# A change to a kernel

A Trainium2 kernel in raw Bass. Each change is traced through the code before it is run; then its result is given, and at the end why.

## The inputs

From the reference program:

~~~python
D_MODEL = 1024
BATCH = 1
SEQ = 512
DEPTH = 2
GRID_W = 64
MIX_WIDTH = 2 * D_MODEL
FOURIER_WIDTH = MIX_WIDTH // 2
N_FOURIER_GROUPS = 4
FOURIER_GROUP = FOURIER_WIDTH // N_FOURIER_GROUPS
ATTN_WIDTH = MIX_WIDTH - FOURIER_WIDTH
HEAD_DIM = 128
N_Q_HEADS = ATTN_WIDTH // HEAD_DIM
N_KV_HEADS = 2
Q_PER_KV = N_Q_HEADS // N_KV_HEADS
KV_WIDTH = N_KV_HEADS * HEAD_DIM
Q_BLOCK = 128
ROPE_THETA = 10000.0
ROPE_AXIS_DIM = HEAD_DIM // 2
RNN_WIDTH = MIX_WIDTH
N_RNN_BLOCKS = 16
RNN_BLOCK = RNN_WIDTH // N_RNN_BLOCKS
CONV_WIDTH = 4
CONV_LEFT = 2
RG_LRU_C = 8.0
NORM_EPS = 1e-6
EVEN_IN_WIDTH = 2 * FOURIER_WIDTH + ATTN_WIDTH + 2 * KV_WIDTH + ATTN_WIDTH
EVEN_SPLITS = (FOURIER_WIDTH,
               2 * FOURIER_WIDTH,
               2 * FOURIER_WIDTH + ATTN_WIDTH,
               2 * FOURIER_WIDTH + ATTN_WIDTH + KV_WIDTH,
               2 * FOURIER_WIDTH + ATTN_WIDTH + 2 * KV_WIDTH)
DEPTH_2 = 1
CHUNK = 64
EPS = 1e-6
GDN_HEADS = 8
GDN_DK = 128
def setup_inputs(seed=0):
    out = dict(first_inputs(seed))
    for name, value in second_inputs(seed + 1).items():
        if name != "x":
            out[name + "_2"] = value
    return out
def setup_inputs(seed=0):
    import zlib
    import numpy as np
    out = dict(_drawn_inputs(seed))
    spreads = {}
    factors = {'q_gain': 8.0,
     'k_gain': 4.675,
     'gate_a_b': 8.0,
     'gate_x_b': 5.785,
     'gdn_out_norm_w_2': 3.96,
     'hgrn_out_norm_w_2': 2.722,
     'norm_xattn_w_2': 5.196,
     'norm_mem_w_2': 5.15,
     'router_group_b_2': 64.0,
     'router_expert_b_2': 30.743,
     'final_norm_w_2': 7.628,
     'norm_ffn_w_2': 8.0}
    for name, (base, spread) in spreads.items():
        noise = np.random.default_rng([zlib.crc32(name.encode()), seed]).standard_normal(out[name].shape)
        drawn = base * np.exp(spread * noise) if base else spread * noise
        out[name] = jnp.asarray(drawn.astype(out[name].dtype))
    for name, factor in factors.items():
        out[name] = (out[name] * factor).astype(out[name].dtype)
    return out
~~~

## The kernel

This version passes the check below. Parts that the changes do not touch are left out, as marked.

~~~python
from contextlib import ExitStack
import numpy as np
import concourse.bass as bass
from concourse import mybir
F32 = mybir.dt.float32
F32R = mybir.dt.float32r
I32 = mybir.dt.int32
U32 = mybir.dt.uint32
ACT = mybir.ActivationFunctionType
ALU = mybir.AluOpType
AX = mybir.AxisListType
P = 128
SEQ = 512
NT = SEQ // P
D = 1024
KD = D // P
HD = 128
EPS = 1e-6
BIG = 1e30
GROUPS, GROUP = 4, 256
NQ, NKV = 8, 2
# ... lines 22 to 24 left out
HEADS = 8
QC = 64
MEM = 256
XH, XD = 4, 256
# ... lines 29 to 58 left out
    col = (s % grid_w).astype(np.float32)[:, None] * inv[None, :]
# ... lines 60 to 83 left out
def build(nc, io):
    ctx = ExitStack()
    sems = {}
    REUSED = {
# ... lines 88 to 140 left out
        "e_in4": ("x_in3", 48),
        "mem_in": ("gain_in", 32),
# ... lines 143 to 149 stand in the diff
        "hnT_pe": ("g_kvT", 2 * HEADS),
        "rt_taken": ("g_ready", 1),
# ... lines 152 to 163 left out
    def after(name, n):
        return sem(name), (REUSED[name][1] + n if name in REUSED else n)
    def sem(name):
        if name in REUSED:
            name = REUSED[name][0]
        if name not in sems:
            sems[name] = ctx.enter_context(nc.semaphore(name))
        return sems[name]
# ... lines 172 to 186 left out
    def view(name, region, shape, dtype=F32, at=0):
        return nc.alloc_sbuf_tensor_at(name, shape, dtype, offset=regions + region * REG + at)
# ... lines 189 to 191 left out
    m_hgrn, m_before, ones, iota = (masks[:, k] for k in (9, 10, 11, 12))
# ... lines 193 to 201 left out
    psum = [ctx.enter_context(nc.psum_tensor(f"bank{b}", [P, 512], F32)) for b in range(8)]
# ... lines 203 to 211 left out
    units, panels = [], []
# ... lines 213 to 255 left out
    odd_in, odd_out = io["odd_w_in"][0], io["odd_w_out"][0]
# ... lines 257 to 259 left out
    pn = {}
# ... lines 261 to 288 left out
    resid = view("resid", 0, [P, NT, D])
# ... lines 290 to 292 left out
    normed = {"even": xs, "odd": view("xs_odd", 4, [P, NT, D]), "final": view("xs_final", 7, [P, NT, D]), "x": xs, "ffn": xs, "last": xs}
# ... lines 294 to 307 left out
    q_tok, kv_tok = view("q_tok", 3, [P, NT, NQ * HD]), view("kv_tok", 4, [P, NT, 2 * NKV * HD])
    agate = view("agate", 7, [P, NQ, SEQ])
    qkT = view("qkT", 1, [P, NQ + NKV, SEQ])
    rot1 = view("rot1", 4, [P, NQ, HD], at=8192)
    rot2 = view("rot2", 4, [P, NQ, HD], at=12288)
# ... lines 313 to 316 left out
    mixa_hi, mixa_lo = view("mixa_hi", 3, [P, NQ, SEQ], F32R), view("mixa_lo", 7, [P, NQ, SEQ], F32R)
# ... lines 318 to 321 left out
    rr = view("rr", 3, [P, 8, SEQ])
    ri = view("ri", 4, [P, 8, SEQ])
# ... lines 324 to 329 stand in the diff
    wab_lo = view("wab_lo", 0, [P, KD, 2 * HEADS], F32R, at=2048)
    ab_rows = view("ab_rows", 0, [2 * HEADS, SEQ], at=4096)
# ... lines 332 to 343 left out
    og = view("og", 3, [P, NT, D])
# ... lines 345 to 351 left out
    hv = view("hv", 4, [P, NT, D])
    hexp = view("hexp", 5, [P, HEADS, SEQ])
    hcum = view("hcum", 6, [P, HEADS, SEQ])
    hkd = view("hkd", 6, [P, HEADS, NT, P])
# ... lines 356 to 383 left out
    before = scratch("before", [P, NT + 1, NE])
# ... lines 385 to 423 left out
    SS, RS, DECAY, HALF, LBC, OML, ST, SUMS = 0, 4, 8, 40, 72, 80, 96, 136
    T0, T1, T2, T3 = 200, 232, 264, 296
    ABC, GG, BETA, NBETA, CUM, ECUM, EREST, SB, ELAST, PICK, DEC8 = 328, 392, 424, 456, 488, 520, 552, 584, 616, 648, 712
    qk_gain = small[:, ABC:ABC + 2 * HD].rearrange("p (k d) -> p k d", d=HD)
    def col(c, n=1):
        return small[:, c:c + n]
# ... lines 430 to 439 left out
        def wait(self):
            self.eng.wait_ge(self.sem, self.n)
        def link(self, ins):
            self(ins)
            self.wait()
# ... lines 445 to 463 left out
    rows_at, feat_at = {}, {}
    r = f = 0
    for name, tiles, features in (("even", NT, KD), ("odd", NT, KD), ("final", NT, 0), ("mix", NT, KD), ("mem", MEM // P, KD),
                                  ("x", NT, KD), ("ffn", NT, 0), ("last", NT, 0)):
        rows_at[name], feat_at[name] = r, f
# ... lines 469 to 477 stand in the diff
        if name == "mem":
            return psum[base + f // 2][:, (f % 2) * MEM:(f % 2) * MEM + MEM]
# ... lines 480 to 485 left out
    def _(sp):
        x_rows = io["x"][0].rearrange("(t p) d -> p t d", p=P)
        def x_tiles(ts):
            for t in ts:
                sp.dma_start(resid[:, t], x_rows[:, t]).then_inc(sem(f"x_in{t}"), 16)
# ... lines 491 to 545 left out
        for t in range(NT):
            sp.wait_ge(sem("norm_rows"), at_row("last", t))
            sp.dma_start(out[:, t], resid[:, t]).then_inc(sem("out_saved"), 16)
# ... lines 549 to 552 left out
    def _(pool):
        def load(dst, src, name):
            pool.dma_start(dst, src).then_inc(sem(name), 16)
        def rows(r, k, src):
# ... lines 557 to 589 left out
        pool.wait_ge(sem("norm_rows"), at_row("odd", NT - 1))
        load(r_dram.rearrange("(t p) d -> p t d", p=P), resid[:], "resid_out")
# ... lines 592 to 601 left out
                gate_weights(blk + 2)
        pool.wait_ge(sem("rg_prod"), RB)
# ... lines 604 to 610 stand in the diff
        pool.wait_ge(*after("h_saved", 16))
        load(w_ab[:], w2[:, AB:AB + 2 * HEADS].rearrange("(k p) n -> p k n", p=P), "w_ab_in")
# ... lines 613 to 618 left out
        def part(e, dst, level):
            return pool.tensor_tensor(dst, gs[e][2][:], m_level[level].unsqueeze(1).to_broadcast([P, 2, P]), ALU.mult)
        for n in range(0, 2 * HEADS, 4):
            for e in range(4):
                pool.wait_ge(sem("g_M"), 2 * (n + e) + 2)
                part(e, nm16[e][:, 1], 0).then_inc(sem("g_M16"), 1)
            for e in range(4):
# ... lines 626 to 631 left out
                part(e, gs[e][0][:], 1).then_inc(sem("g_M32"), 1)
            for e in range(4):
                pool.wait_ge(*after("g_intra", n + e + 1))
                part(e, gs[e][1][:], 2).then_inc(sem("g_M64"), 1)
            for e in range(4):
                pool.wait_ge(sem("g_R4pe"), n + e + 1)
                part(e, nm16[e][:, 0], 3).then_inc(sem("g_M128"), 1)
# ... lines 639 to 642 left out
        last = panels[pn["br_b"][-1]]
        pool.wait_ge(sem("panel_done"), last["done"] + last["nj"])
# ... lines 645 to 651 left out
        pool.wait_ge(sem("norm_rows"), at_row("ffn", NT - 1))
# ... lines 653 to 664 left out
        def scatter(b):
            pool.wait_ge(sem("y_out"), 2 * b + 2)
            if b == NE - 1:
                pool.wait_ge(*after("y_part", 1))
# ... lines 669 to 692 left out
    def _(pe):
        stage_n = [0]
        def stage(wait=True):
            stage_n[0] += 1
            if wait:
                together(pe, stage_n[0])
# ... lines 699 to 722 left out
                    mm.then_inc(sem("panel_done"), 1)
            if not last_unit and pan["nj"] - 1 in js:
                mm.then_inc(sem("unit_used"), 1)
        def banks_free(p):
            if p >= 2:
                old = panels[p - 2]
                pe.wait_ge(sem("evac_act" if old["evac"] == "A" else "evac_dve"), old["at"] + old["nj"])
# ... lines 730 to 734 left out
        def turn(name, t, fs):
            pe.wait_ge(sem("norm_rows"), at_row(name, t))
# ... lines 737 to 740 left out
        def norm(name, after_panels=None):
# ... lines 742 to 745 left out
            for half, p in enumerate(after_panels):
                pe.wait_ge(sem("evac_dve"), panels[p]["at"] + panels[p]["nj"])
# ... lines 748 to 766 left out
        stage(wait=False)
# ... lines 768 to 808 left out
        stage(wait=False)
        pe.wait_ge(sem("y_mix"), 4)
        pe.wait_ge(sem("y_odd"), 4)
        gemm(pn["f_gate"][0:1], hT, True)
        pe.wait_ge(sem("y_mix"), KD)
# ... lines 814 to 823 left out
        stage(wait=False)
# ... lines 825 to 827 left out
        stage(wait=False)
# ... lines 829 to 841 left out
        stage(wait=False)
# ... lines 843 to 862 left out
        def mix(k):
# ... lines 864 to 886 left out
        stage(wait=False)
# ... lines 888 to 890 left out
        stage(wait=False)
        norm("odd", pn["even_out"])
        stage(wait=False)
        def tall(p, act_in):
            old = panels[p - 2]
            pe.wait_ge(sem("evac_act" if old["evac"] == "A" else "evac_dve"), old["at"] + old["nj"])
# ... lines 897 to 906 left out
                mm.then_inc(sem("panel_done"), 1)
        def gates(blk):
            src = panels[pn["xr"][blk // 2]]
            pe.wait_ge(sem("evac_dve"), src["at"] + blk % 2 + 1)
# ... lines 911 to 923 left out
        stage(wait=False)
# ... lines 925 to 944 left out
                    mm.then_inc(sem("panel_done"), 1)
# ... lines 946 to 956 left out
        stage(wait=False)
        for j in (2, 3):
            pe.wait_ge(sem("evac_dve"), panels[pn["odd_out"][1]]["evac_at"][j])
# ... lines 960 to 989 left out
        def two(e, b, at, f, inc=None):
# ... lines 991 to 994 left out
        def two_T(e, b, at, f, inc=None):
# ... lines 996 to 1037 left out
        stage(wait=False)
        last = panels[pn["qkv2"][-2]]
        pe.wait_ge(sem("evac_dve"), last["at"] + last["nj"])
        grams(0, (2,))
        others(0, (0, 1))
        last = panels[pn["qkv2"][-1]]
        pe.wait_ge(sem("evac_dve"), last["at"] + last["nj"])
# ... lines 1045 to 1141 left out
        stage(wait=False)
# ... lines 1143 to 1145 left out
        last = panels[pn["i"][-1]]
        pe.wait_ge(sem("evac_act"), last["at"] + last["nj"])
        for h in range(HEADS):
            pe.wait_ge(*after("h_kd", h + 1))
# ... lines 1150 to 1172 stand in the diff
                if h % 4 == 0 and t >= 2:
                    pe.wait_ge(*after("hs_o", 2 * (t - 2) + h // 4 + 1))
                pe.wait_ge(*after("hs_S", HEADS * 2 * t + h + 1))
                for s in range(2):
                    r = slice(s * QC, s * QC + QC)
                    pe.matmul(bk[r, cs], hqT[:, h, t * P + s * QC:t * P + s * QC + QC], hstate[(2 * t + s) % 3][:, h],
                              start=True, stop=False, skip_group_check=True)
                mm = pe.matmul(bk[:, cs], hintra[:, t, h], hv[:, t, h * P:h * P + P], start=False, stop=True,
# ... lines 1181 to 1186 stand in the diff
        stage(wait=False)
        def merged_in(k):
# ... lines 1189 to 1192 left out
        stage(wait=False)
        banks_free(pn["mix_out"][1])
        gemm_unit(pn["mix_out"][1], 0, merged_in, False)
        last = panels[pn["mix_out"][0]]
        pe.wait_ge(sem("evac_dve"), last["at"] + last["nj"])
        for t in range(MEM // P):
            pe.wait_ge(sem("norm_rows"), at_row("mem", t))
# ... lines 1200 to 1242 left out
        last = panels[pn["xq"][0]]
# ... lines 1244 to 1247 left out
        stage(wait=False)
# ... lines 1249 to 1266 left out
        stage(wait=False)
        gemm_unit(pn["xo"][0], 1, attended, False)
        gemm(pn["xo"][1:2], attended, False)
        stage(wait=False)
        first = 4 * (pn["xo"][0] % 2)
        def turn_ffn(t, fs):
            pe.wait_ge(sem("norm_rows"), at_row("ffn", t))
# ... lines 1274 to 1277 left out
        for half, p in enumerate(pn["xo"]):
            pe.wait_ge(sem("evac_dve"), panels[p]["at"] + panels[p]["nj"])
# ... lines 1280 to 1297 left out
        def rows_T(b, first=False):
# ... lines 1299 to 1301 left out
            for f in range(KD):
                rows = xg[:, 512 * (f // 4) + f % 4:512 * (f // 4) + 512:4]
# ... lines 1304 to 1309 left out
        def gate_up(b, first=False):
            if not first:
                pe.wait_ge(sem("gu_out"), 2 * b)
            for u in range(4):
# ... lines 1314 to 1316 left out
                for k in range(4):
                    f = 4 * (u % 2) + k
                    rows = bT[:, f].rearrange("p s r -> p (s r)")
# ... lines 1320 to 1377 left out
    def _(act):
        stage_n = [0]
        next_hi = [0]
        def stage(wait=True):
            stage_n[0] += 1
            act.activation(mark_a[0:1, 0:1], mark_a[0:1, 1:2], ACT.Copy).then_inc(sem("act_stage"), 1)
            if wait:
                together(act, stage_n[0])
        def hi_to(m_end):
            while next_hi[0] < min(m_end, len(split_of)):
                m = next_hi[0]
                n = split_of[m]
                raw_arrived(act, n)
                if m >= SPL and m not in apart:
                    act.wait_ge(sem(unit_free[m - SPL][0]), unit_free[m - SPL][1])
                act.activation(split_to(m)[0][:], raw[n % RAW][:], ACT.Copy).then_inc(sem("hi_done"), 1)
                next_hi[0] += 1
# ... lines 1395 to 1408 left out
                act.wait_ge(sem("panel_done"), panels[p]["done_at"][j])
# ... lines 1410 to 1414 left out
        def square(name, src, t):
            act.activation((mem_xs if name == "mem" else normed[name])[:, t], src[:, t], ACT.Square,
                           accum_out=col(SS + t)).then_inc(sem("norm_ss"), 1)
        def root(name, t):
            act.wait_ge(sem("norm_var"), at_row(name, t))
            act.activation(col(RS + t), col(SS + t), ACT.Sqrt).then_inc(sem("norm_std"), 1)
        def norm_rows(name, src, tiles=range(NT), added=None):
            for t in tiles:
                if added:
                    act.wait_ge(sem("evac_dve"), panels[added]["evac_at"][t])
                square(name, src, t)
                root(name, t)
        def norm_T(name, g, hi, nt=NT):
            for f in range(KD):
                act.wait_ge(sem("norm_T"), feat_at[name] + (f | 1 if name == "mem" else f) + 1)
                bank = norm_bank(name, f)
                act.activation(hi[:, f], bank, ACT.Copy, scale=pcol(g + f)).then_inc(sem("norm_hi"), 1)
# ... lines 1432 to 1442 left out
        stage(wait=False)
# ... lines 1444 to 1453 left out
        stage(wait=False)
        act.wait_ge(sem("lam_abs"), 1)
        act.activation(col(T1, 32), col(T0, 32), ACT.Exp, scale=-1.0).then_inc(sem("lam_exp"), 1)
        act.wait_ge(*after("lb_diff", 1))
        act.activation(col(T3, 8), col(T2, 8), ACT.Sigmoid).then_inc(sem("lb_sig"), 1)
# ... lines 1459 to 1470 left out
        act.activation(col(ST, 40), col(ST, 40), ACT.Sqrt).then_inc(sem("qk_std"), 1)
        gemm(pn["a_gate"], to(lambda x, j: agate[:, 4 * x + j], ACT.Silu), ahead=0)
        stage(wait=False)
        for i in [i for i in range(3 * NT) if i % 3 != 1]:
            act.wait_ge(sem("qkT_done"), i + 1)
            t, hg = i // 3, i % 3
            n = min(4, NQ + NKV - 4 * hg)
            act.activation(qkT[:, 4 * hg:4 * hg + n, t * P:t * P + P],
                           qkT_bank(i)[:, 0:n * P].rearrange("p (h s) -> p h s", s=P), ACT.Copy).then_inc(sem("qkT_act"), 1)
        act.activation(mark_a[0:1, 2:3], mark_a[0:1, 1:2], ACT.Exp)
        stage(wait=False)
        n_i = NQ * NT
# ... lines 1483 to 1492 left out
        for i in range(n_i):
            act.wait_ge(sem("at_max"), i + 1)
            if i >= 4:
# ... lines 1496 to 1507 stand in the diff
        head_hi(NQ - 1)
        stage()
        gemm(pn["even_out"], None, ahead=1)
        stage(wait=False)
        norm_rows("odd", resid, added=pn["even_out"][-1])
        norm_T("odd", G_ODD, hT_hi)
        stage(wait=False)
        def conv_base(i):
            for j in range(2):
# ... lines 1517 to 1519 left out
                act.wait_ge(sem("panel_done"), tall_end(pn["xr"][i], j))
                act.activation(xc[:, f % XC], tall_bank(pn["xr"][i], j)[:], ACT.Identity, scale=pcol(CONV_W + 2 * RB + f),
# ... lines 1522 to 1524 left out
                act.wait_ge(sem("panel_done"), tall_end(pn["r_gate"][i], j))
# ... lines 1526 to 1537 left out
        def tanhs(b):
            if b < 2:
                act.wait_ge(sem("resid_out"), 16)
            for it, c in its_of(b):
                act.wait_ge(sem("gate_sig"), 2 * it + 1)
                act.activation(rt[:, it % 8], rr[:, it % 8], ACT.Tanh, scale=col(HALF + c)).then_inc(sem("rg_tanh"), 1)
        def exps(b):
            for it, c in its_of(b):
                act.wait_ge(sem("rg_tanh"), it + 1)
                act.activation(rr[:, it % 8], rr[:, it % 8], ACT.Exp, scale=col(DECAY + c)).then_inc(sem("rg_a"), 1)
        def roots(b):
            act.wait_ge(sem("rg_floor"), b + 1)
            quad = rt[:, BATCH * b % 8:BATCH * b % 8 + BATCH]
            act.activation(quad, quad, ACT.Sqrt).then_inc(sem("rg_sqrt"), 1)
        def rnn_hi(k):
            act.wait_ge(sem("panel_done"), tall_end(pn["r_gate"][-1]))
# ... lines 1554 to 1556 left out
        for s in range(4):
# ... lines 1558 to 1574 left out
            hi_to(m + 4)
# ... lines 1576 to 1579 left out
            hi_to(m + 5)
            sigmoids(4 * s)
        stage(wait=False)
# ... lines 1583 to 1585 left out
        hi_to(OUT0 + 2)
        rnn_hi(1)
        tanhs(6)
        hi_to(OUT0 + 3)
# ... lines 1590 to 1595 left out
        hi_to(OUT0 + 4)
        exps(7)
        roots(7)
        hi_to(OUT0 + 7)
# ... lines 1600 to 1618 stand in the diff
                act.activation(qkvT[:, f], tall_bank(p, j)[:], ACT.Copy, scale=pcol(CONV2 + 72 + f)).then_inc(sem("conv2_base"), 1)
        def silu2(n):
            done = panels[pn["qkv2"][n]]
            act.wait_ge(sem("evac_dve"), done["at"] + done["nj"])
            pair = qkvT[:, 2 * n:2 * n + 2]
            act.activation(pair, pair, ACT.Silu).then_inc(sem("silu2"), 1)
        def l2_root(a):
            act.wait_ge(*after("l2_var", a + 1))
            act.activation(l2_rows[a][:], l2_rows[a][:], ACT.Sqrt).then_inc(sem("l2_std"), 1)
# ... lines 1628 to 1637 left out
        def gbank(e, b, at=0, n=256):
# ... lines 1639 to 1645 left out
        def decays(n, es, slot, name):
            for e in es:
                act.wait_ge(*after(name, n + e + 1))
                for c in range(2):
                    k = (2 * (e % 2) + c) * HEADS + (n + e) // 2
                    ins = act.activation(gs[e][slot][:, c], gs[e][slot][:, c], ACT.Exp, bias=col((GG if slot == 1 else CUM) + k),
                                         scale=1.0 if slot == 1 else -1.0)
# ... lines 1653 to 1655 left out
        for n in range(3 * HEADS // 2):
# ... lines 1657 to 1673 left out
            if n == 3:
# ... lines 1675 to 1679 left out
                act.activation(col(T3, 8), gdn_par[:, 0], ACT.Exp).then_inc(sem("g_act"), 1)
                act.wait_ge(*after("g_abs", 1))
                act.activation(col(T1, 32), col(T1, 32), ACT.Exp, scale=-1.0).then_inc(sem("g_act"), 1)
# ... lines 1683 to 1701 left out
        stage(wait=False)
# ... lines 1703 to 1737 left out
        for t in range(NT):
            for hg in range(2):
                act.wait_ge(*after("s_ope", 2 * t + hg + 1))
                act.activation(u_tok[:, t, 4 * hg:4 * hg + 4], psum[2 + hg][:].rearrange("p (h d) -> p h d", d=P),
                               ACT.Copy).then_inc(sem("s_o"), 1)
        def branch(b, w_panels):
            act.wait_ge(sem("o_var"), 1 + (1 if b == "b" else 0))
            act.activation(col(ST, 32), col(ST, 32), ACT.Sqrt).then_inc(sem("o_std"), 1)
# ... lines 1746 to 1756 left out
            if b == "b":
                last = panels[w_panels[0]]
                for k in range(2):
                    act.wait_ge(sem("evac_dve"), last["at"] + 4 * k + 4)
# ... lines 1761 to 1765 left out
        def exps(hs):
            for h in hs:
                act.wait_ge(*after("h_q", h + 1))
                act.activation(hexp[:, h], hcum[:, h], ACT.Exp, scale=-1.0).then_inc(sem("h_en"), 1)
# ... lines 1770 to 1777 left out
        for h in H8:
            act.wait_ge(*after("h_cum", h + 1))
            act.activation(hexp[:, h], hcum[:, h], ACT.Exp).then_inc(sem("h_e"), 1)
            act.activation(col(DEC8 + 8 * h, 8), hcum[:, h, QC - 1::QC], ACT.Exp).then_inc(sem("h_dec"), 1)
# ... lines 1782 to 1788 left out
        for h in H8:
            act.wait_ge(sem("h_kdT"), h + 1)
            act.activation(hkd[:, h], psum[h][:].rearrange("p (t d) -> p t d", d=P), ACT.Copy).then_inc(sem("h_kdev"), 1)
        stage()
        for t in range(NT):
            for hg in range(2):
                act.wait_ge(*after("hs_ope", 2 * t + hg + 1))
# ... lines 1796 to 1804 left out
        stage(wait=False)
        hi_to(next_hi[0] + 1)
        last = panels[pn["mix_out"][-1]]
        act.wait_ge(sem("evac_dve"), last["at"] + last["nj"])
# ... lines 1809 to 1814 left out
        n_x = XH * NT
# ... lines 1816 to 1826 left out
        for i in range(n_x):
# ... lines 1828 to 1830 left out
            act.activation(xprobs[i % 4][:], psum[4 + i % 4][:, 0:MEM], ACT.Exp, bias=col(T0 + i), scale=XD ** -0.5,
                           accum_out=col(SUMS + i)).then_inc(sem("xa_exp"), 1)
            if i == 2:
                read(pn["xq"][1], 1, to(lambda x, j: xqT[:, 4 + j]))
                stage(wait=False)
            if i >= 2:
# ... lines 1837 to 1843 stand in the diff
        xhead_hi(XH - 1)
        stage()
# ... lines 1846 to 1852 left out
        stage(wait=False)
        norm_rows("ffn", resid, added=pn["xo"][-1])
# ... lines 1855 to 1954 left out
    def _(dve):
        own = Chain(dve, "dve_own")
        stage_n = [0]
        next_lo = [0]
        def stage(wait=True):
            stage_n[0] += 1
            dve.memset(mark_d[0:1, 0:1], 0.0).then_inc(sem("dve_stage"), 1)
            if wait:
                together(dve, stage_n[0])
# ... lines 1964 to 1987 left out
        def read_one(p, x, j, evac):
            dve.wait_ge(sem("panel_done"), panels[p]["done_at"][j])
            evac(x, j, psum[4 * (p % 2) + j]).then_inc(sem("evac_dve"), 1)
# ... lines 1991 to 1995 left out
        def variance(name, t):
            dve.wait_ge(sem("norm_ss"), at_row(name, t))
            dve.tensor_scalar(col(SS + t), col(SS + t), 1.0 / D, EPS, ALU.mult, ALU.add).then_inc(sem("norm_var"), 1)
        def scale(name, src, t, rows=None, gain=None):
            out = rows if rows is not None else (mem_xs if name == "mem" else normed[name])
            dve.wait_ge(sem("norm_std"), at_row(name, t))
            own.link(dve.reciprocal(col(RS + t), col(RS + t)))
            if gain is None:
                ins = dve.tensor_scalar(out[:, t], src[:, t], col(RS + t), None, ALU.mult)
            else:
                ins = dve.scalar_tensor_tensor(out[:, t], src[:, t], col(RS + t), gain[:], ALU.mult, ALU.mult)
            ins.then_inc(sem("norm_rows"), 1)
        def norm_rows(name, src, tiles=range(NT), add=None, **kw):
            for x, t in enumerate(tiles):
                if add:
                    add(t)
                if x:
                    scale(name, src, tiles[x - 1], **kw)
                variance(name, t)
            scale(name, src, tiles[-1], **kw)
# ... lines 2016 to 2062 left out
        stage(wait=False)
# ... lines 2064 to 2069 left out
        for i in range(KD):
# ... lines 2071 to 2076 left out
            dve.tensor_copy(ymixT[:, i, 0:SEQ:HS], psum[i][:, 0:HS + 1:HS]).then_inc(sem("y_mix"), 1)
        stage(wait=False)
        dve.wait_ge(sem("par_done"), 4)
        dve.scalar_tensor_tensor(col(T0, 32), pcol(LAM, 32), -1.0, pcol(LAM, 32), ALU.mult, ALU.max).then_inc(sem("lam_abs"), 1)
        dve.tensor_tensor(col(T2, 8), pcol(LB, 8), pcol(LB + 8, 8), ALU.subtract).then_inc(sem("lb_diff"), 1)
# ... lines 2082 to 2098 left out
        last = panels[pn["qkv"][-1]]
        dve.wait_ge(sem("evac_act"), last["at"] + last["nj"])
        dve.tensor_scalar(col(ST, 40), col(ST, 40), 1.0 / HD, EPS, ALU.mult, ALU.add).then_inc(sem("qk_var"), 1)
# ... lines 2102 to 2106 left out
        for t in range(NT):
            if t in (1, 2):
                lo_to(next_lo[0] + 1)
            for buf, h0, n, gi in parts:
# ... lines 2111 to 2120 left out
                last = dve.tensor_tensor(x, rot1[:, 0:n], rot2[:, 0:n], ALU.add)
# ... lines 2122 to 2125 left out
        stage(wait=False)
# ... lines 2127 to 2130 left out
        stage(wait=False)
        n_i = NQ * NT
# ... lines 2133 to 2144 left out
        for i in range(n_i):
# ... lines 2146 to 2148 left out
            own.link(dve.reciprocal(col(SUMS + i), col(SUMS + i)))
            dve.tensor_scalar(probs[i % 4][:], probs[i % 4][:], col(SUMS + i), None, ALU.mult).then_inc(sem("at_norm"), 1)
            if i % NT == 3 and i >= NT:
# ... lines 2152 to 2158 stand in the diff
        head_lo(NQ - 1)
        stage()
        gemm(pn["even_out"], add_to(resid), ahead=1, read_last=False)
        stage(wait=False)
        def added(ps):
            return lambda t: read_one(ps[-1], len(ps) - 1, t, add_to(resid))
        norm_rows("odd", resid, add=added(pn["even_out"]))
        norm_T("odd", G_ODD, hT_hi, hT_lo)
        stage(wait=False)
        def conv(i):
            for j in range(2):
# ... lines 2170 to 2172 left out
                dve.wait_ge(sem("panel_done"), tall_end(pn["xr"][i], j))
                def tap(n, dst, src):
                    return dve.scalar_tensor_tensor(x[:, dst], bank[:, src], pcol(CONV_W + n * RB + f), x[:, dst], ALU.mult, ALU.add)
                own.link(tap(0, slice(2, SEQ), slice(0, SEQ - 2)))
                own.link(tap(1, slice(1, SEQ), slice(0, SEQ - 1)))
                tap(3, slice(0, SEQ - 1), slice(1, SEQ)).then_inc(sem("evac_dve"), 1)
# ... lines 2179 to 2221 left out
        stage(wait=False)
# ... lines 2223 to 2240 left out
        dve.wait_ge(sem("resid_back"), 16)
        stage(wait=False)
# ... lines 2243 to 2275 stand in the diff
                f, bank = 2 * n + j, tall_bank(p, j)
                dve.wait_ge(sem("conv2_base"), f + 1)
                dve.wait_ge(sem("panel_done"), tall_end(p, j))
# ... lines 2279 to 2283 left out
                ins.then_inc(sem("evac_dve"), 1)
        def th(c):
            return col(c, 32).rearrange("p (t h) -> p t h", h=HEADS)
        def decays():
# ... lines 2288 to 2291 left out
            dve.scalar_tensor_tensor(col(T1, 32), col(T0, 32), -1.0, col(T0, 32), ALU.mult, ALU.max).then_inc(sem("g_abs"), 1)
            dve.wait_ge(*after("g_act", 3))
            softplus(col(T0, 32), col(T1, 32), col(GG, 32), col(T2, 32), 32)
            own.link(dve.scalar_tensor_tensor(th(GG), th(GG), -1.0, col(T3, 8).unsqueeze(1).to_broadcast([P, NT, HEADS]),
# ... lines 2296 to 2298 left out
        def l2_variance(a):
            dve.wait_ge(*after("l2_ss", a + 1))
            dve.tensor_scalar(l2_rows[a][:], psum[a][0:HEADS], EPS, (float(HD), 1.0)[a], ALU.add, ALU.mult).then_inc(sem("l2_var"), 1)
        def l2_inverse(a):
            dve.wait_ge(*after("l2_std", a + 1))
            dve.reciprocal(l2_rows[a][:], l2_rows[a][:]).then_inc(sem("l2_inv"), 1)
# ... lines 2305 to 2312 left out
        def gbank(e, b, at=0):
# ... lines 2314 to 2372 left out
        stage(wait=False)
# ... lines 2374 to 2414 left out
        for t in range(NT):
            s_in, s_out = gstate[t % 2], gstate[(t + 1) % 2]
            for hg in range(2):
                hs = slice(4 * hg, 4 * hg + 4)
                if t:
                    dve.wait_ge(*after("s_ws", 2 * (t - 1) + hg + 1))
                    dve.wait_ge(*after("s_ds", 2 * (t - 1) + hg + 1))
# ... lines 2422 to 2425 left out
            if t < NT - 1:
# ... lines 2427 to 2430 left out
                for hg in range(2):
                    hs = slice(4 * hg, 4 * hg + 4)
                    dve.wait_ge(*after("s_ds", 2 * t + hg + 1))
# ... lines 2434 to 2438 left out
        def branch(b, w_panels):
# ... lines 2440 to 2443 left out
            dve.tensor_scalar(col(ST, 32), col(ST, 32), 1.0 / HD, EPS, ALU.mult, ALU.add).then_inc(sem("o_var"), 1)
# ... lines 2445 to 2485 left out
        def scale_keys(hs):
# ... lines 2487 to 2489 left out
            for h in hs:
# ... lines 2491 to 2496 left out
                dve.tensor_tensor(cum, col(T0 + 8 * h, 8).unsqueeze(2).to_broadcast([P, SEQ // QC, QC]), cum, ALU.subtract).then_inc(sem("h_d"), 1)
# ... lines 2498 to 2501 left out
        last = panels[pn["f"][-1]]
# ... lines 2503 to 2513 left out
        last = panels[pn["q"][-1]]
# ... lines 2515 to 2518 left out
        gemm(pn["i"], None)
        dve.wait_ge(sem("h_kdT"), HEADS)
# ... lines 2521 to 2527 stand in the diff
            for s in range(2):
                n = 2 * t + s
                s_in, s_out = hstate[n % 3], hstate[(n + 1) % 3]
                for h in H8:
                    if h % 4 == 0:
                        dve.wait_ge(*after("hs_kv", 2 * n + h // 4 + 1))
                        if n:
                            dve.wait_ge(*after("hs_S", HEADS * n))
# ... lines 2536 to 2538 left out
                    dve.scalar_tensor_tensor(s_out[:, h], s_in[:, h], col(DEC8 + 8 * h + n), kv, ALU.mult, ALU.add).then_inc(sem("hs_S"), 1)
# ... lines 2540 to 2543 left out
        norm_rows("mem", mem_tok, range(MEM // P))
        dve.wait_ge(sem("h_back"), 16)
        gemm(pn["mix_out"], add_to(resid), ahead=1, before_last=lambda: norm_T("mem", G_MEM, memT_hi, memT_lo, MEM // P))
        stage(wait=False)
        lo_to(next_lo[0] + 1)
        norm_rows("x", resid)
# ... lines 2550 to 2553 left out
        stage(wait=False)
        n_x = XH * NT
        def xrow_max(i):
# ... lines 2557 to 2564 stand in the diff
        xrow_max(0)
        xrow_max(1)
        for i in range(n_x):
            if i + 2 < n_x:
                xrow_max(i + 2)
            dve.wait_ge(*after("xa_exp", i + 1))
# ... lines 2571 to 2579 stand in the diff
        def gu_lo(b, us):
            for u in us:
                dve.wait_ge(sem("gu_hi"), 4 * b + u + 1)
                dve.tensor_tensor(e_lo[u][:], eraw[u][:], f32(e_hi[u][:]), ALU.subtract).then_inc(sem("gu_lo"), 1)
        stage(wait=False)
        dve.wait_ge(*after("router_in", 16 * 5))
        norm_rows("ffn", resid, add=added(pn["xo"]), gain=ffn_gain)
# ... lines 2587 to 2600 left out
        own.link(dve.tensor_tensor(logits[:], psum[4 * (pn["xo"][0] % 2)][:, 0:NT * R].rearrange("p (t n) -> p t n", n=R),
                                   b_router[:].unsqueeze(1).to_broadcast([P, NT, R]), ALU.add))
        def bc(ap, n):
            return ap.unsqueeze(2).to_broadcast([P, NT, n])
# ... lines 2605 to 2672 left out
        dve.tensor_tensor(hot_b[:], hot_b[:], slot_id[:].unsqueeze(2).to_broadcast(wide), ALU.mult).then_inc(sem("rt_taken"), 1)
# ... lines 2674 to 2725 left out
        dve.tensor_copy(y_last[:, 512:], psum[7][0:BLK]).then_inc(sem("y_part"), 1)
# ... lines 2727 to 2736 left out
        def sum_up(t):
# ... lines 2738 to 2741 left out
            dve.scalar_tensor_tensor(resid[:, t], picked[t][:, 1], weight[:, 1, t:t + 1], resid[:, t], ALU.mult, ALU.add).then_inc(sem("summed"), 1)
# ... lines 2743 to 2751 left out
def kernel(**inputs):
# ... lines 2753 to 2757 left out
    io = {name: nc.dram_tensor(name, a.shape, mybir.dt.from_np(a.dtype), kind="ExternalInput").ap()
          for name, a in arrays.items()}
    io["out"] = nc.dram_tensor("out", (1, SEQ, D), F32, kind="ExternalOutput").ap()
# ... lines 2761 to 2763 left out
~~~

## The check

Each version is built for the chip and then run in the instruction-level simulator with its race detector on. The run must end, and the outputs must be finite and agree with the reference within bounds. A version can fail by a data race, a semaphore race, a deadlock, NaN or inf, wrong values, a read of memory that it has not written, or a refusal by the build. The simulator fills memory that was never written with NaN and refuses most reads of bytes that still belong to an earlier tile.

## Change 1, to the kernel above

~~~diff
--- before.py
+++ after.py
@@ -143,7 +143,9 @@
         "picked01": ("first_in", 32),
         "qkT_dve": ("y_mix", KD),
         "at_lo": ("y_mix", KD + 4),
-        "y_part": ("y_mix", KD + 4 + NQ),
+        "h_rows": ("y_mix", KD + 4 + NQ),
+        "h_mask": ("y_mix", KD + 4 + NQ + NT),
+        "y_part": ("y_mix", KD + 4 + NQ + NT + HEADS),
         "hnT_act": ("rg_tanh", 2 * RB),
         "hnT_dve": ("rg_prod", RB),
         "rt_pe": ("ab_done", 2),
@@ -324,6 +326,7 @@
     rt = view("rt", 0, [P, 8, SEQ])
     rp_hi, rp_lo = view("rp_hi", 1, [P, RB, SEQ], F32R), view("rp_lo", 5, [P, RB, SEQ], F32R)
     final_gain = view("final_gain", 3, [P, D])
+    squared = [view(f"squared{b}", 3, [P, D], at=4096 * (b + 1)) for b in range(3)]
     qkvT = view("qkvT", 3, [P, 3 * HEADS, SEQ])
     w_ab = view("w_ab", 0, [P, KD, 2 * HEADS])
     wab_hi = view("wab_hi", 0, [P, KD, 2 * HEADS], F32R, at=1024)
@@ -469,9 +472,9 @@
         r, f = r + tiles, f + features
     def at_row(name, t):
         if name == "final":
-            return rows_at["final"] + (1, 2, 5, 7)[t]
+            return rows_at["final"] + 2 * t + 1
         if name == "mix":
-            return rows_at["final"] + (3, 4, 6, 8)[t]
+            return rows_at["final"] + 2 * t + 2
         return rows_at[name] + t + 1
     def norm_bank(name, f):
         base = 4 * (pn[{"even": "f_in", "odd": "xr", "mix": "qkv2", "mem": "xk", "x": "xq"}[name]][0] % 2)
@@ -604,7 +607,7 @@
         pool.wait_ge(sem("resid_out"), 16)
         load(resid[:], r_dram.rearrange("(t p) d -> p t d", p=P), "resid_back")
         load(final_gain[:], io["final_norm"].rearrange("(a d) -> a d", a=1).to_broadcast([P, D]), "final_in")
-        pool.wait_ge(sem("norm_rows"), at_row("final", NT - 1))
+        pool.wait_ge(*after("h_rows", NT))
         load(h_dram.rearrange("(t p) d -> p t d", p=P), resid[:], "h_saved")
         pool.wait_ge(sem("norm_lo"), feat_at["mix"] + KD)
         load(hT_dram, hT_lo[:], "hT_saved")
@@ -1150,23 +1153,29 @@
             for t in range(NT):
                 tr = pe.transpose(psum[h][:, t * P:t * P + P], forget[:, h, t * P:t * P + P], ident)
             tr.then_inc(sem("h_kdT"), 1)
+        def chunk_products(t, part):
+            s, hg = part // 2, part % 2
+            if t:
+                pe.wait_ge(*after("hs_S", HEADS * (2 * (t - 1) + s) + 4 * hg + 4))
+            else:
+                pe.wait_ge(*after("h_mask", part + 1))
+                pe.wait_ge(*after("h_kdev", 4 * hg + 4))
+            r = slice(s * QC, s * QC + QC)
+            for h in range(4 * hg, 4 * hg + 4):
+                mm = pe.matmul(psum[part][:, (h % 4) * P:(h % 4) * P + P], hkd[r, h, t], hv[r, t, h * P:h * P + P],
+                               start=True, stop=True)
+            mm.then_inc(sem("hs_kv"), 1)
         for h in range(HEADS):
             pe.wait_ge(*after("h_kdev", h + 1))
             for t in range(NT):
                 ts = slice(t * P, t * P + P)
                 mm = pe.matmul(psum[h][:, ts], hexp[:, h, ts], hqT[:, h, ts], start=True, stop=True)
             mm.then_inc(sem("h_in"), 1)
-        stage()
+            if h >= 4:
+                chunk_products(0, h - 4)
+        stage(wait=False)
+        pe.wait_ge(*after("h_mask", HEADS))
         for t in range(NT):
-            for s in range(2):
-                for h in range(HEADS):
-                    if h % 4 == 0 and t:
-                        pe.wait_ge(*after("hs_S", HEADS * (2 * (t - 1) + s) + 4 * (h // 4) + 4))
-                    r = slice(s * QC, s * QC + QC)
-                    mm = pe.matmul(psum[2 * s + h // 4][:, (h % 4) * P:(h % 4) * P + P], hkd[r, h, t], hv[r, t, h * P:h * P + P],
-                                   start=True, stop=True)
-                    if h % 4 == 3:
-                        mm.then_inc(sem("hs_kv"), 1)
             for h in range(HEADS):
                 bk = psum[4 + 2 * (t % 2) + h // 4]
                 cs = slice((h % 4) * P, (h % 4) * P + P)
@@ -1181,6 +1190,8 @@
                                skip_group_check=True)
                 if h % 4 == 3:
                     mm.then_inc(sem("hs_ope"), 1)
+                if t + 1 < NT and h in (3, 5, 6, 7):
+                    chunk_products(t + 1, (3, 5, 6, 7).index(h))
         stage()
         gemm(pn["og_b"], hT, False)
         branch("b", pn["br_b"])
@@ -1496,12 +1507,12 @@
                 act.wait_ge(sem("at_tr"), i - 3)
             act.activation(probs[i % 4][:], psum[4 + i % 4][:], ACT.Exp, bias=col(T0 + i % 32), scale=HD ** -0.5,
                            accum_out=col(SUMS + i)).then_inc(sem("at_exp"), 1)
+            if i in (8, 12):
+                hi_to(next_hi[0] + 1)
             if i >= 2:
                 evac(i - 2)
             if i % NT == 0 and i >= 2 * NT:
                 head_hi(i // NT - 2)
-            if i in (6, 10):
-                hi_to(next_hi[0] + 1)
         evac(n_i - 2)
         evac(n_i - 1)
         head_hi(NQ - 2)
@@ -1600,19 +1611,19 @@
         rnn_hi(3)
         hi_to(OUT0 + 9)
         stage(wait=False)
-        def mix_rows(t):
+        for t in range(NT):
+            act.wait_ge(sem("evac_dve"), panels[pn["odd_out"][-1]]["evac_at"][t])
+            act.activation(squared[2 * t % 3][:], resid[:, t], ACT.Square, accum_out=col(SS + t)).then_inc(sem("norm_ss"), 1)
             act.wait_ge(sem("norm_rows"), at_row("final", t))
-            norm_rows("mix", resid, (t,))
-        last = pn["odd_out"][-1]
-        norm_rows("final", resid, (0, 1), added=last)
-        mix_rows(0)
-        mix_rows(1)
-        for t in (2, 3):
-            norm_rows("final", resid, (t,), added=last)
-            mix_rows(t)
+            act.activation(squared[(2 * t + 1) % 3][:], normed["mix"][:, t], ACT.Square, accum_out=col(T1 + t)).then_inc(sem("norm_ss"), 1)
+            act.wait_ge(sem("norm_var"), at_row("mix", t))
+            act.activation(col(T2 + t), col(T1 + t), ACT.Sqrt).then_inc(sem("norm_std"), 1)
+            act.activation(col(RS + t), col(SS + t), ACT.Sqrt).then_inc(sem("norm_std"), 1)
         norm_T("mix", G_MIX, hT_hi)
         def conv2_base(n):
             p = pn["qkv2"][n]
+            if n == 0:
+                act.wait_ge(*after("h_rows", NT))
             for j in range(2):
                 f = 2 * n + j
                 act.wait_ge(sem("panel_done"), tall_end(p, j))
@@ -1837,7 +1848,7 @@
                 xevac(i - 2)
             if i % NT == 3 and i >= NT:
                 xhead_hi(i // NT - 1)
-            if i in (4, 6):
+            if i in (8, 12):
                 hi_to(next_hi[0] + 1)
         xevac(n_x - 2)
         xevac(n_x - 1)
@@ -2152,7 +2163,7 @@
                 head_product(i // NT - 1)
             if i % NT == 1 and i >= 2 * NT:
                 head_lo(i // NT - 2)
-            if i in (8, 12):
+            if i in (10, 14):
                 lo_to(next_lo[0] + 1)
         head_product(NQ - 1)
         head_lo(NQ - 2)
@@ -2243,33 +2254,55 @@
         dve.wait_ge(*after("final_in", 16))
         def add(x, t):
             read_one(pn["odd_out"][x], x, t, add_to(resid))
+        xs_mix = normed["mix"]
+        def with_gain(t):
+            dve.wait_ge(sem("evac_dve"), panels[pn["odd_out"][1]]["evac_at"][t])
+            dve.tensor_tensor(xs_mix[:, t], resid[:, t], final_gain[:], ALU.mult).then_inc(sem("norm_rows"), 1)
+        def first_variance(t):
+            dve.wait_ge(sem("norm_ss"), at_row("final", t))
+            own(dve.tensor_scalar(col(T3 + t), col(SS + t), EPS / D, EPS * EPS, ALU.mult, ALU.add))
+            dve.tensor_scalar(col(SS + t), col(SS + t), 1.0 / D, EPS, ALU.mult, ALU.add).then_inc(sem("norm_var"), 1)
+        def both_variances(t):
+            dve.wait_ge(sem("norm_ss"), at_row("mix", t))
+            own.wait()
+            dve.scalar_tensor_tensor(col(T1 + t), col(T1 + t), 1.0 / D, col(T3 + t), ALU.mult, ALU.add).then_inc(sem("norm_var"), 1)
+        def scale_mix(t):
+            dve.wait_ge(sem("norm_std"), rows_at["final"] + 2 * t + 1)
+            own.link(dve.reciprocal(col(T2 + t), col(T2 + t)))
+            dve.tensor_scalar(xs_mix[:, t], xs_mix[:, t], col(T2 + t), None, ALU.mult).then_inc(sem("norm_rows"), 1)
         def scale_final(t):
-            scale("final", resid, t, rows=resid, gain=final_gain)
+            dve.wait_ge(sem("norm_std"), rows_at["final"] + 2 * t + 2)
+            own.link(dve.reciprocal(col(RS + t), col(RS + t)))
+            dve.scalar_tensor_tensor(resid[:, t], resid[:, t], col(RS + t), final_gain[:], ALU.mult, ALU.mult).then_inc(sem("h_rows"), 1)
         add(0, 0)
         add(0, 1)
         add(1, 0)
-        variance("final", 0)
+        with_gain(0)
+        first_variance(0)
         add(1, 1)
+        both_variances(0)
+        scale_mix(0)
+        with_gain(1)
+        first_variance(1)
+        add(0, 2)
+        both_variances(1)
+        scale_mix(1)
+        add(1, 2)
+        with_gain(2)
         scale_final(0)
-        variance("final", 1)
-        variance("mix", 0)
+        first_variance(2)
+        add(0, 3)
+        both_variances(2)
+        scale_mix(2)
+        add(1, 3)
+        with_gain(3)
         scale_final(1)
-        scale("mix", resid, 0)
-        add(0, 2)
-        variance("mix", 1)
-        scale("mix", resid, 1)
-        add(1, 2)
-        variance("final", 2)
-        add(0, 3)
-        scale_final(2)
-        variance("mix", 2)
-        add(1, 3)
-        scale("mix", resid, 2)
-        variance("final", 3)
-        scale_final(3)
-        variance("mix", 3)
-        scale("mix", resid, 3)
+        first_variance(3)
+        both_variances(3)
+        scale_mix(3)
         norm_T("mix", G_MIX, hT_hi, hT_lo)
+        for t in (2, 3):
+            scale_final(t)
         def conv2(n):
             p = pn["qkv2"][n]
             for j in range(2):
@@ -2521,7 +2554,7 @@
         for h in H8:
             dve.wait_ge(*after("h_in", h + 1))
             dve.tensor_tensor(hintra[:, :, h], psum[h][:].rearrange("p (t j) -> p t j", j=P),
-                              m_hgrn.unsqueeze(1).to_broadcast([P, NT, P]), ALU.mult)
+                              m_hgrn.unsqueeze(1).to_broadcast([P, NT, P]), ALU.mult).then_inc(sem("h_mask"), 1)
         stage()
         own.link(dve.memset(hstate[0][:], 0.0))
         for t in range(NT):
@@ -2557,8 +2590,8 @@
             dve.wait_ge(*after("xa_sc", i + 1))
             own.link(dve.tensor_reduce(col(T0 + i), psum[4 + i % 4][:, 0:MEM], AX.X, ALU.max))
             dve.tensor_scalar(col(T0 + i), col(T0 + i), -XD ** -0.5, None, ALU.mult).then_inc(sem("xa_max"), 1)
-        def xhead_lo(h):
-            for c in range(2):
+        def xhead_lo(h, cs=range(2)):
+            for c in cs:
                 dve.wait_ge(*after("xa_hi", 2 * h + c + 1))
                 dve.tensor_tensor(xo_lo[:, 2 * h + c], psum[2 + c][:], f32(xo_hi[:, 2 * h + c]),
                                   ALU.subtract).then_inc(sem("xa_lo"), 1)
@@ -2571,9 +2604,12 @@
             own.link(dve.reciprocal(col(SUMS + i), col(SUMS + i)))
             dve.tensor_scalar(xprobs[i % 4][:], xprobs[i % 4][:], col(SUMS + i), None, ALU.mult).then_inc(sem("xa_norm"), 1)
             if i % NT == 3 and i >= NT:
-                xhead_lo(i // NT - 1)
-            if i in (4, 6):
+                xhead_lo(i // NT - 1, (0,))
+            if i % NT == 0 and i >= 2 * NT:
+                xhead_lo(i // NT - 2, (1,))
+            if i in (6, 10):
                 lo_to(next_lo[0] + 1)
+        xhead_lo(XH - 2, (1,))
         xhead_lo(XH - 1)
         stage()
         gemm(pn["xo"], add_to(resid), read_last=False)
~~~

### Trace

1. Hunks in order.
- REUSED: `h_rows` and `h_mask` go on semaphore `y_mix`; the base of `y_part` moves.
- Views: `squared[0..2]`, region 3, bytes 4096 to 16384.
- `at_row`: final is 2t+1, mix is 2t+2.
- Pool: the save of `resid` waits on `h_rows`.
- PE, h part: `chunk_products`, banks 0 to 3, moved early; one `stage()` becomes `stage(wait=False)` plus an `h_mask` wait.
- ACT, self-attention: `hi_to` at 8 and 12, before `evac`.
- ACT, final/mix norms: new loop on SS, T1, T2, RS, `squared`; `conv2_base(0)` waits on `h_rows`.
- ACT, cross-attention: `hi_to` at 8 and 12.
- DVE, self-attention: `lo_to` at 10 and 14.
- DVE, final/mix norms rewritten.
- DVE, mask: increments `h_mask`.
- DVE, cross-attention: `xhead_lo` is split by c; `lo_to` at 6 and 10.

2. Semaphore values on `y_mix`. `y_mix` ends at 8, `qkT_dve` adds 4 (i%3==1 in 12) for 12, `at_lo` adds 8 for 20. `h_rows` adds NT=4 for 24, `h_mask` adds 8 for 32, and `y_part` starts at 32. The new bases are 20, 24 and 32. All these printed increments are DVE's, in that program order. The counts close. Any other alias of `y_mix` in the omitted table lines cannot be checked.

3. Norm counters. ACT per t increments `norm_ss` to 2t+1 (resid) and 2t+2 (`xs_mix`). DVE's `first_variance` waits for the first and `both_variances` for the second, each followed by `norm_var`, giving 2t+1 and 2t+2; their order is 0,0,1,1,2,2,3,3. ACT waits for `norm_var` 2t+2, then writes T2 (`norm_std` 2t+1) and RS (2t+2). `scale_mix` waits for 2t+1 and `scale_final` for 2t+2. `norm_rows` gets `with_gain(t)` = 2t+1 and `scale_mix(t)` = 2t+2; the DVE order is g0,m0,g1,m1,g2,m2,g3,m3. PE's `turn("mix", t)` therefore sees finished rows. The total is still 8.

4. Do these waits form a cycle? t=0: `add(1,0)`, g0, ACT square, fv0, `add(1,1)`, bv0 needs `norm_ss` 2, which needs g0 only. ACT then needs `norm_var` 2, and m0 needs `norm_std` 1. t=2: `add(1,2)`, g2, `scale_final(0)` (std 2, long met), fv2, `add(0,3)`, bv2. t=3 ends with m3, then `norm_T`, then `scale_final(2)` and `(3)`. ACT's `norm_T` comes before its `h_rows` wait in `conv2_base(0)`, so DVE's `norm_T` can finish and reach those scales. No cycle. The order of adds, 00,01,10,11,02,12,03,13, equals the old one, so `evac_at` stays true.

5. Is the algebra right? With y = x·g and v = ss/D + eps, h = y/√v, and h/√(mean(h²)+eps) = y/√(mean(y²)+eps·v). T3 holds `SS*EPS/D + EPS*EPS`, which is eps·v; it is computed before SS is overwritten by v. `both_variances` gives T1/D + T3. It matches. T3 is written through `own(...)` and read after `own.wait()`; the Trainium skill says the DVE drain alone does not make a same-engine read safe, and this wait supplies the semaphore. `with_gain` waits on the evac count before it reads `resid`. `scale_mix` reads `xs_mix` after `norm_std`, which follows ACT's `norm_rows` wait, so the gain product has landed.

6. Write after read. `scale_mix` overwrites `xs_mix[:, t]` after ACT's square of it (std follows). `scale_final` overwrites `resid[:, t]` after ACT's first square, by std 2t+2, and after DVE's own `with_gain`. Pool's save and the later `w_ab` load over region 0 wait for `h_rows` 4 and `h_saved`. T1 to T3 were last used by earlier phases; ACT's T3 write at n == 3 comes after the `h_rows` wait, which follows the last T3 read.

7. Does region 3 hold live bytes? `final_gain` is 0 to 4096, the three scratch tiles reach 16384, the size of `rr`. ACT writes `squared[0]` only after `evac_dve` of odd_out's last panel, which DVE increments after its work on `rr` and after `final_in` and `resid_back`. The slots are 0,1,2,0,1,2,0,1, written by ACT alone and never read. `qkvT` f=0 lies over `final_gain`, whose last reader is now `scale_final(3)`; this would be a race without `act.wait_ge(*after("h_rows", NT))` at n == 0, which closes it.

8. `xs_mix` is defined in omitted lines. It is now first written after `add(1, 0)`. In both versions tiles 2 and 3 of the last odd_out panel may still be running. The printed lines show no conflict.

9. PE, early products. h=4: `h_in` 5 is issued into bank 4, then part 0 waits `h_mask` 1 and `h_kdev` 4 and writes bank 0. The mask op 0 needs `h_in` 1 and the eight `h_kdT`, which PE issues before its `h_in` loop, so no cycle. h=5: part 1 waits mask 2 and kdev 8; ACT's kdev needs only `h_kdT`. The `h_in` matmuls there use banks 4 to 7, so no open bank is touched. `hv` is covered by the earlier `evac_act` wait of panel i.

10. What did the dropped PE wait protect? Printed `stage` on PE only calls `together`. Banks 4 to 7 still hold h_in results that DVE reads; `h_mask` 8 before the t loop covers them and `hintra`. ACT's evacuations were waited for by kdev. The `hstate[0]` memset precedes hs_S 1, which PE waits for before h=0. DVE has waited `h_in` 8 before it, so `hexp` readers are done.

11. The state loop. DVE waits `hs_kv` 4t+2s+hg+1, and the parts are issued in order 0 to 3 after h=3,5,6,7. For t=0: part 0 of t=1 waits hs_S 4, met at h=3; part 1 waits 8; part 2 waits 12, from n=1, whose `hs_kv` 3 was issued long before; part 3 waits 16. Even if the omitted DVE wait asked, at n=2t+1, for its own group's `hs_ope` of this t, group 0's is given at h=3 and group 1's at h=7 before part 3. The ring of three is safe for n=2t+1: it overwrites the slot read at t-1. Last trip, t=3: no chunk. A bank is rewritten only after DVE's reads, by hs_S. Products use banks 0 to 3 and outputs 4 to 7, so no `first_mm` of the one clears the other's bits. The alias of `hs_kv` is in omitted lines and is not judged.

12. Self-attention: ACT's hi at i=8 and 12, DVE's lo at 10 and 14. DVE's i=10 needs exp 10, which ACT reaches after hi 8. ACT's `head_hi(0)` at i=8 still precedes DVE's `head_lo(0)` at i=9. No cycle.

13. Cross-attention reverses the lead: DVE's lo at i=6 may need ACT's hi at i=8. Is that a deadlock? Before it, DVE has issued `xrow_max(8)` and the normalisation of 6. ACT's i=8 needs `xa_max` 9 and `xevac(6)`, which needs the norm of 6. Both are given. At i=10, `xrow_max(12)` and norm 10 are issued, and ACT's i=12 needs just these; head 1's hi at ACT 11 needs head 0's two lo, done at DVE 7 and 8. It closes.

14. `xhead_lo` order: i=7 (0,c0), 8 (0,c1), 11 (1,c0), 12 (1,c1), 15 (2,c0), then (2,c1), then head 3. That is 8 increments in the old order.

15. Weighing. No fault follows from the printed lines. The riskiest new access is ACT's `qkvT` write over `final_gain`, closed by the `h_rows` wait; next is the early `chunk_products` into banks 0 to 3, closed by `h_mask` part+1. What remains is the omitted semaphore aliases and the place of `xs_mix`. The forecast is a pass.

Verdict before the run: it passes the check (chance of passing: 80 in 100).

### Result

The version passed the check. It also gave the right result on a Trainium2 chip.

## Why change 1 passed

A near version failed with a data race:

~~~text
RaceCondition: Single-core race (core 0)
READ(resid_64) without proper synchronization with prior op WRITE(resid_64) which is DVE instruction #618, but this READ is only synchronized with DVE instructions through #615.
Prior Instruction I-14307 : DVE TensorTensor wait:S[panel_done]>=77 out=[dt.float32@resid_64_set:[[4096, 128], [1, 512]]] in=[dt.float32@bank4_set:[[512, 128], [1, 512]], dt.float32@resid_64_set:[[4096, 128], [1, 512]]] op=AluOpType.add  update:S[evac_dve]++1
[cut]
~~~

From that version to this one:

~~~diff
--- before.py
+++ after.py
@@ -327,5 +327,5 @@
     rp_hi, rp_lo = view("rp_hi", 1, [P, RB, SEQ], F32R), view("rp_lo", 5, [P, RB, SEQ], F32R)
     final_gain = view("final_gain", 3, [P, D])
-    squared = view("squared", 3, [P, D], at=4096)
+    squared = [view(f"squared{b}", 3, [P, D], at=4096 * (b + 1)) for b in range(3)]
     qkvT = view("qkvT", 3, [P, 3 * HEADS, SEQ])
     w_ab = view("w_ab", 0, [P, KD, 2 * HEADS])
@@ -1614,7 +1614,7 @@
         for t in range(NT):
             act.wait_ge(sem("evac_dve"), panels[pn["odd_out"][-1]]["evac_at"][t])
-            act.activation(squared[:], resid[:, t], ACT.Square, accum_out=col(SS + t)).then_inc(sem("norm_ss"), 1)
+            act.activation(squared[2 * t % 3][:], resid[:, t], ACT.Square, accum_out=col(SS + t)).then_inc(sem("norm_ss"), 1)
             act.wait_ge(sem("norm_rows"), at_row("final", t))
-            act.activation(squared[:], normed["mix"][:, t], ACT.Square, accum_out=col(T1 + t)).then_inc(sem("norm_ss"), 1)
+            act.activation(squared[(2 * t + 1) % 3][:], normed["mix"][:, t], ACT.Square, accum_out=col(T1 + t)).then_inc(sem("norm_ss"), 1)
             act.wait_ge(sem("norm_var"), at_row("mix", t))
             act.activation(col(T2 + t), col(T1 + t), ACT.Sqrt).then_inc(sem("norm_std"), 1)
@@ -1623,4 +1623,6 @@
         def conv2_base(n):
             p = pn["qkv2"][n]
+            if n == 0:
+                act.wait_ge(*after("h_rows", NT))
             for j in range(2):
                 f = 2 * n + j
@@ -2255,4 +2257,5 @@
         xs_mix = normed["mix"]
         def with_gain(t):
+            dve.wait_ge(sem("evac_dve"), panels[pn["odd_out"][1]]["evac_at"][t])
             dve.tensor_tensor(xs_mix[:, t], resid[:, t], final_gain[:], ALU.mult).then_inc(sem("norm_rows"), 1)
         def first_variance(t):
~~~

The weakest place is `with_gain(0)`, issued directly after `add(1, 0)`: both are DVE instructions, and the second reads the `resid[:, 0]` half that the first has just written. `dve.wait_ge(sem("evac_dve"), panels[pn["odd_out"][1]]["evac_at"][t])` keeps it right, because `read_one` puts the `evac_dve` increment on the add itself.

The near version lacks that wait. Its message names the prior write: DVE #618, `op=AluOpType.add`, from `bank4` into `resid_64`, with `evac_dve` ++1. The later read is synchronized only through #615. The message cuts off the reader; likely it is the `with_gain(0)` multiply after `add(1, 0)`.

The deciding rule is on a skill page, and the message fits it: program order on the Vector engine, its drain included, does not make a read after write safe. The page names a semaphore or one intervening DVE op as removing the stale read.

In the kernel before the change, `variance("final", t)` waited for ACT's `norm_ss`, and ACT had waited for `evac_dve`, so `scale_final` was ordered through ACT. The `squared` slots and the `h_rows` wait also differ, but the message shows neither; a version lacking only one of them was not run.

The passing version also gave the right result on the chip.

The trace in hindsight. Step 5 decided it: "`with_gain` waits on the evac count before it reads `resid`", the line the near version lacks. Step 15 ranks the `qkvT` write over `final_gain` first instead, a place the near message does not show.

The recount agrees: semaphore bases 20, 24 and 32; `squared` slots 0,1,2,0,1,2,0,1; `hs_S` waits 4, 8, 12 and 16 for t=1; eight `xa_lo` increments.

Steps 2, 8, 10, 11 and 13 lean on left-out lines (other aliases, the place of `xs_mix`, `together`, the `hs_kv` alias and DVE's state-loop wait, the bank waits of the cross-attention heads). The pass settles these doubts for the simulator, and the correct chip run adds its own evidence.

To carry over. When a reordering places a Vector instruction after the Vector instruction that writes its input, check for a wait that covers the write or an explicit drain, especially where the old consumer was ordered through a round trip over another engine.
